# A change to a kernel

A Trainium2 kernel in Tile for eight cores. Each change is traced through the code before it is run; then its result is given, and at the end why.

## The inputs

From the reference program:

~~~python
D_MODEL = 1024
BATCH = 1
SEQ = 512
DEPTH = 2
CHUNK = 64
N_MIXERS = 2
N_A_LAYERS = (DEPTH + 1) // 2
N_B_LAYERS = DEPTH // 2
PLE_DIM = 256
FFN_HIDDEN = 2816
ML_HEADS = 4
ML_DQK = D_MODEL // 4
ML_DV = D_MODEL // 2
ML_INNER = ML_HEADS * ML_DV
ML_QK = ML_HEADS * ML_DQK
ML_CONV = 4
ML_IN_COLS = 2 * ML_QK + 2 * ML_INNER + 2 * ML_HEADS
GM_BLOCK = 128
GM_GROUPS = 8
GM_WIDTH = 2 * D_MODEL
GM_GDIM = GM_WIDTH // GM_GROUPS
DN_ALPHA = (2.0 * DEPTH) ** 0.25
DN_BETA = (8.0 * DEPTH) ** -0.25
LN_EPS = 1e-5
kernel_name = 'hybrid_mlstm_gmlp_macaron_deepnorm'
_drawn_inputs = setup_float32
def setup_float32(seed: int = 0) -> dict:
    key = jax.random.key(0)
    ks = jax.random.split(key, 32)
    nrm = lambda k, shape: jax.random.normal(k, shape, jnp.float32)
    D, F = D_MODEL, FFN_HIDDEN
    ml_b_in = 0.02 * nrm(ks[8], (N_A_LAYERS, ML_IN_COLS))
    ml_b_in = ml_b_in.at[:, -ML_HEADS:].add(jnp.linspace(3.0, 6.0, ML_HEADS, dtype=jnp.float32))
    return {
        'x': nrm(ks[0], (BATCH, SEQ, D)),
        'p': nrm(ks[1], (DEPTH, BATCH, SEQ, PLE_DIM)),
        'ln_g': 1.0 + 0.02 * nrm(ks[2], (DEPTH, 4, D)),
        'ln_b': 0.02 * nrm(ks[3], (DEPTH, 4, D)),
        'ffn1_wgu': nrm(ks[4], (DEPTH, D, 2 * F)) * D ** -0.5,
        'ffn1_wd': nrm(ks[5], (DEPTH, F, D)) * (F ** -0.5 * DN_BETA),
        'ffn2_wgu': nrm(ks[6], (DEPTH, D, 2 * F)) * D ** -0.5,
        'ffn2_wd': nrm(ks[7], (DEPTH, F, D)) * (F ** -0.5 * DN_BETA),
        'ml_w_in': nrm(ks[9], (N_A_LAYERS, D, ML_IN_COLS)) * D ** -0.5,
        'ml_b_in': ml_b_in,
        'ml_conv': nrm(ks[10], (N_A_LAYERS, ML_CONV, 2 * ML_QK)) * ML_CONV ** -0.5,
        'ml_norm_g': 1.0 + 0.02 * nrm(ks[11], (N_A_LAYERS, ML_INNER)),
        'ml_w_out': nrm(ks[12], (N_A_LAYERS, ML_INNER, D)) * (ML_INNER ** -0.5 * DN_BETA),
        'gm_w_in': nrm(ks[13], (N_B_LAYERS, D, 2 * GM_WIDTH)) * D ** -0.5,
        'gm_b_in': 0.02 * nrm(ks[14], (N_B_LAYERS, 2 * GM_WIDTH)),
        'gm_vn_g': 1.0 + 0.02 * nrm(ks[15], (N_B_LAYERS, GM_WIDTH)),
        'gm_vn_b': 0.02 * nrm(ks[16], (N_B_LAYERS, GM_WIDTH)),
        'gm_ws': nrm(ks[17], (N_B_LAYERS, GM_GROUPS, GM_BLOCK, GM_BLOCK)) * GM_BLOCK ** -0.5,
        'gm_bs': 1.0 + 0.02 * nrm(ks[18], (N_B_LAYERS, GM_GROUPS, GM_BLOCK)),
        'gm_w_out': nrm(ks[19], (N_B_LAYERS, GM_WIDTH, D)) * (GM_WIDTH ** -0.5 * DN_BETA),
        'ple_wp': nrm(ks[20], (DEPTH, PLE_DIM, D)) * (PLE_DIM ** -0.5 * DN_BETA),
        'ple_wg': nrm(ks[21], (DEPTH, D, D)) * D ** -0.5,
        'ple_bg': 0.02 * nrm(ks[22], (DEPTH, D)),
    }
def setup_float32(seed=0):
    import zlib
    import numpy as np
    out = dict(_drawn_inputs(seed))
    spreads = {}
    factors = {'ml_norm_g': 23.067,
     'gm_b_in': 7.543,
     'gm_vn_g': 37.043,
     'gm_vn_b': 39.154,
     'gm_bs': 34.094,
     'ple_bg': 24.51}
    for name, (base, spread) in spreads.items():
        noise = np.random.default_rng([zlib.crc32(name.encode()), seed]).standard_normal(out[name].shape)
        drawn = base * np.exp(spread * noise) if base else spread * noise
        out[name] = __import__('jax').numpy.asarray(drawn.astype(out[name].dtype))
    for name, factor in factors.items():
        out[name] = (out[name] * factor).astype(out[name].dtype)
    return out
def setup_inputs():
    return {k: jnp.asarray(v).astype(jnp.bfloat16) for k, v in setup_float32(0).items()}
~~~

## The kernel

This version passes the check below. Parts that the changes do not touch are left out, as marked.

~~~python
import heapq
import numpy as np
import concourse.bass as bass
from concourse import mybir
AF = mybir.ActivationFunctionType
OP = mybir.AluOpType
BF = mybir.dt.bfloat16
F32 = mybir.dt.float32
I32 = mybir.dt.int32
ET = mybir.EngineType
EIGHT = ("core_a", "core_b", "hbm")
D = 1024
FH = 2816
FS = 352
ALPHA = 4.0 ** 0.25
EPS = 1e-5
GROUP = [list(range(8))]
NQ = 4
J = 16
def input_shard_spec():
    return {
        "ffn1_wd": (None, EIGHT, None),
# ... lines 23 to 35 left out
    def __init__(self, gen, key, ready, n):
        self.gen, self.key, self.ready, self.n, self.end = gen, key, ready, n, ready
    def __lt__(self, other):
        return (self.ready, self.n) < (other.ready, other.n)
class Emitter:
    SEM = 0.13
    def __init__(self):
        self.now = 0.0
        self.free = {}
        self.heap = []
        self.n = 0
        self.cur = None
        self.fill = None
        self.idle = 0.0
        self.res = {"s": 3, "u": 3, "d": 1, "attn": 3, "dm": 2, "snd": 2}
    def take(self, tag):
        while not self.res[tag]:
            yield 0.05
        self.res[tag] -= 1
    def take_main(self, tag):
        while not self.res[tag]:
            self._jump()
        self.res[tag] -= 1
    def give(self, tag):
        self.res[tag] += 1
    def op(self, eng, dur):
        t0 = self.now if self.cur is None else self.cur.ready
        if eng == "PE":
            t0 = max(t0, self.now)
        end = max(self.free.get(eng, 0.0), t0) + dur
        self.free[eng] = end
        if eng == "PE":
            self.now = end
        if self.cur is not None:
            self.cur.end = max(self.cur.end, end)
        return end
    def start(self, gen, key=None, delay=0.0):
        self.n += 1
        heapq.heappush(self.heap, Chain(gen, key, self.now + self.SEM + delay, self.n))
# ... lines 75 to 77 left out
        ch.end = ch.ready
# ... lines 79 to 87 left out
    def tick(self):
        while self.heap and self.heap[0].ready <= self.now:
            self._step()
    def _jump(self):
        t = self.heap[0].ready
        if t > self.now:
            self.idle += t - self.now
            self.now = t
            if self.idle > 0.3 and self.fill:
                self.fill(self.idle)
                self.idle = 0.0
        self._step()
    def wait(self, key):
        self.idle = 0.0
        while any(h.key == key for h in self.heap):
            self._jump()
    def drain(self):
        while self.heap:
            self._jump()
def free_size(ap):
    n = 1
    for d in ap.shape[1:]:
        n *= d
    return n
class Modeled:
    def __init__(self, em, eng, real):
        self.em, self.eng, self.real = em, eng, real
    def __getattr__(self, name):
        f = getattr(self.real, name)
        if self.eng == "PE":
            def cost(o, a):
                return max(free_size(o) / 1950, 0.028) * (4 if len(a) > 1 and a[1].dtype == F32 else 1)
        elif self.eng == "ACT":
            def cost(o, a):
                return 0.1 + free_size(o) / 1200
        elif self.eng == "DVE":
            def cost(o, a):
                return 0.068 + free_size(o) / 960
        else:
            def cost(o, a):
                return 0.1 + free_size(o) / 500
        def call(*a, **k):
            o = k["out"] if "out" in k else a[0]
            self.em.op(self.eng, cost(o, a))
            return f(*a, **k)
        return call
def kernel(tc, ins, outs):
    nc = tc.nc
    V, S, T, G, SP = nc.vector, nc.scalar, nc.tensor, nc.gpsimd, nc.sync
    out = outs[0]
    ins = {k: v[tuple(slice(None) for _ in v.shape)] for k, v in ins.items()}
    em = Emitter()
    V, S, T, G = Modeled(em, "DVE", V), Modeled(em, "ACT", S), Modeled(em, "PE", T), Modeled(em, "Pool", G)
# ... lines 141 to 148 left out
    ):
        xT = [ap.tile([128, 8, 8, J], BF, name=f"xT{c}") for c in range(NQ)]
        rA = [ap.tile([128, 8, 8, J], BF, name=f"rA{c}") for c in range(NQ)]
        mst = [ap.tile([128, 8, 2], F32, name=f"mst{c}") for c in range(NQ)]
        gst = [ap.tile([128, 8, 2], F32, name=f"gst{c}") for c in range(NQ)]
        rP = [ap.tile([128, 8, J], BF, name=f"rP{c}") for c in range(NQ)]
        yo = ap.tile([128, 8, D], BF, name="yo")
# ... lines 156 to 158 left out
        ):
            sems = iter(cc.sems)
            def gather(dst, src, pattern):
                s = next(sems)
                inc = cc.remote_dma_broadcast_einops(dst, src, remote_sem=s, repeat=pattern)
                cc.wait_inc(s, inc, acquire=[dst])
            xin = [tp.tile([128, D], BF, name="xc")] + [yo[:, c, :] for c in range(1, NQ)]
            SP.dma_start(out=xin[0][:], in_=ins["x"][0][0:128, :])
            pid = nc.partition_id()
            head = pid // 2
            queue = []
            def wload(dst, src, paced=True):
                d = SP.dma_start(out=dst, in_=src)
                if paced and len(queue) >= 2:
                    tc.add_manual_dep(
                        d.ins, queue[-2].ins.name,
                        mybir.DependencyInfo(mybir.DependencyClass.Sync, mybir.DependencyReason.DATA),
                        reason="at most two weight loads ahead of an exchange")
                queue.append(d)
            kp = lambda a: a.rearrange("(k p) c -> p k c", p=128)
            def load_ffn(which, i, paced=True):
                wgu = wp.tile([128, 8, 2, FS], BF, name="wgu", bufs=2)
                src = ins[f"ffn{which}_wgu"][i]
                for kk in range(0, 8, 2):
                    rows = src[kk * 128:(kk + 2) * 128, :]
                    for gu in range(2):
                        wload(wgu[:, kk:kk + 2, gu, :], kp(rows[:, bass.ds(pid * FS + gu * FH, FS)]), paced)
                if not paced:
                    SP.dma_start(out=xin[1], in_=ins["x"][0][128:256, :])
                wd = wp.tile([128, 3, D], BF, name="wd", bufs=2)
                dsrc = ins[f"ffn{which}_wd"][i]
                for k in range(2):
                    wload(wd[:, k, :], dsrc[k * 128:(k + 1) * 128, :], paced)
                wload(wd[0:96, 2, :], dsrc[256:352, :], paced)
                return wgu, wd
            ffnw = {}
            ffnw[(1, 0)] = load_ffn(1, 0, paced=False)
            SP.dma_start(out=xin[2], in_=ins["x"][0][256:384, :])
            SP.dma_start(out=xin[3], in_=ins["x"][0][384:512, :])
            warm = cp.tile([1, 1], F32, name="warm")
            V.memset(warm[:], 0.0)
            S.activation(warm[:], warm[:], AF.Silu)
            xo_rows = cp.tile([64, D], BF, name="xo_rows")
            for c in range(NQ):
                nc.scalar.dma_start(out=xo_rows[c * J:(c + 1) * J, :], in_=ins["x"][0][bass.ds(pid * J + c * 128, J), :])
            rows1 = cp.tile([128, 128], BF, name="rows1")
            nc.scalar.dma_start(out=rows1[0:64, :], in_=ins["ln_g"].rearrange("i j (m p) -> (i j m) p", p=128))
            nc.scalar.dma_start(out=rows1[64:128, :], in_=ins["ln_b"].rearrange("i j (m p) -> (i j m) p", p=128))
            bin_ = ins["ml_b_in"][0]
            conv = ins["ml_conv"][0]
            rows2 = cp.tile([32, 128], BF, name="rows2")
            V.memset(rows2[:], 0.0)
            r1 = lambda a: a.rearrange("(m p) -> m p", p=128)
            for m in range(4):
                SP.dma_start(out=rows2[4 * m:4 * m + 4, :], in_=conv[0:4, bass.ds(head * 256 + (m // 2) * 1024 + (m % 2) * 128, 128)])
            SP.dma_start(out=rows2[16:18, :], in_=r1(ins["ml_norm_g"][0]))
            SP.dma_start(out=rows2[18:20, :], in_=r1(ins["gm_b_in"][0][bass.ds(pid * 256, 256)]))
            SP.dma_start(out=rows2[20:22, :], in_=r1(ins["gm_vn_g"][0]))
            SP.dma_start(out=rows2[22:24, :], in_=ins["ple_bg"])
            SP.dma_start(out=rows2[24:26, :], in_=r1(bin_[bass.ds(head * 256, 256)]))
            SP.dma_start(out=rows2[26:28, :], in_=r1(bin_[bass.ds(head * 256 + 1024, 256)]))
            SP.dma_start(out=rows2[28:30, :], in_=r1(bin_[bass.ds(pid * 256 + 4096, 256)]))
            wml = wp.tile([128, 8, 1026], BF, name="wml")
            msrc = ins["ml_w_in"][0]
            def mcol(dst, off):
                for kk in range(0, 8, 4):
                    wload(wml[:, kk:kk + 4, dst:dst + 256], kp(msrc[kk * 128:(kk + 4) * 128, bass.ds(off, 256)]), paced=False)
            mcol(0, head * 256)
            mlb = cp.tile([1, 258], BF, name="mlb")
            brow = lambda dst, off, n: SP.dma_start(out=mlb[:, dst:dst + n], in_=bin_[bass.ds(off, n)].unsqueeze(0))
            brow(0, pid * 256 + 2048, 256)
            brow(256, head + 6144, 1)
            brow(257, head + 6148, 1)
            mcol(256, head * 256 + 1024)
            with nc.allow_non_contiguous_dma(reason="two gate columns"):
                wload(wml[:, :, 1024:1025], kp(msrc[:, bass.ds(head + 6144, 1)]), paced=False)
                wload(wml[:, :, 1025:1026], kp(msrc[:, bass.ds(head + 6148, 1)]), paced=False)
            mcol(768, pid * 256 + 2048)
            mcol(512, pid * 256 + 4096)
            wmlo = wp.tile([128, 2, D], BF, name="wmlo")
            for k in range(2):
                wload(wmlo[:, k], ins["ml_w_out"][0][k * 128:(k + 1) * 128, :])
            ffnw[(2, 0)] = load_ffn(2, 0)
            def load_ple(i):
                wg = wp.tile([128, 8, 128], BF, name="wpg", bufs=2)
                wpp = wp.tile([128, 2, 128], BF, name="wpp", bufs=2)
                wload(wpp[:], kp(ins["ple_wp"][i]))
                wload(wg[:], kp(ins["ple_wg"][i]))
                return wg, wpp
            pin = []
            for i in range(2):
                t = cp.tile([128, NQ, 256], BF, name=f"pin{i}")
                wload(t[:], ins["p"][i, 0].rearrange("(c p) f -> p c f", p=128))
                pin.append(t)
            plew = [load_ple(0), load_ple(1)]
            gmv_row = cp.tile([1, 256], BF, name="gmv_row")
            SP.dma_start(out=gmv_row[:], in_=ins["gm_b_in"][0][bass.ds(pid * 256 + 2048, 256)].unsqueeze(0))
            ws_sb = cp.tile([128, 128], BF, name="ws_sb")
            SP.dma_start(out=ws_sb[:], in_=ins["gm_ws"][0, 0])
            bs_row = cp.tile([1, 128], BF, name="bs_row")
            SP.dma_start(out=bs_row[:], in_=ins["gm_bs"][0])
            vb_row = cp.tile([1, 256], BF, name="vb_row")
            SP.dma_start(out=vb_row[:], in_=ins["gm_vn_b"][0:1, :])
            btm = cp.tile([64, 256], BF, name="btm")
            for q in range(4):
                SP.dma_start(out=btm[q * J:(q + 1) * J, :], in_=ins["ln_b"][1, 3, q * 256:(q + 1) * 256].unsqueeze(0).to_broadcast([J, 256]))
            def load_gm():
                wgm = wp.tile([128, 8, 512], BF, name="wml")
                gsrc = ins["gm_w_in"][0]
                for uv in (1, 0):
                    for kk in range(0, 8, 4):
                        wload(wgm[:, kk:kk + 4, uv * 256:(uv + 1) * 256], kp(gsrc[kk * 128:(kk + 4) * 128, bass.ds(pid * 256 + uv * 2048, 256)]))
                wgmo = wp.tile([128, 2, D], BF, name="wmlo")
                for k in range(2):
                    wload(wgmo[:, k], ins["gm_w_out"][0][k * 128:(k + 1) * 128, :])
                return wgm, wgmo
            gmw = []
            ones = cp.tile([128, 128], BF, name="ones")
            V.memset(ones[:], 1.0)
            ident = cp.tile([128, 128], BF, name="ident")
            V.memset(ident[:], 1.0)
            G.affine_select(out=ident[:], in_=ident[:], pattern=[[-1, 128]], compare_op=OP.is_equal, fill=0.0, base=0, channel_multiplier=1)
            onesD = cp.tile([128, 128], BF, name="onesD")
            V.memset(onesD[:], 1.0 / D)
            onesf = cp.tile([128, 128], F32, name="onesf")
            V.memset(onesf[:], 1.0)
            zcol = cp.tile([128, 1], F32, name="zcol")
            V.memset(zcol[:], 0.0)
            triu = cp.tile([128, 128], F32, name="triu")
            V.memset(triu[:], 1.0)
            G.affine_select(out=triu[:], in_=triu[:], pattern=[[1, 128]], compare_op=OP.is_ge, fill=0.0, base=0, channel_multiplier=-1)
            big = cp.tile([128, 128], F32, name="big")
            V.memset(big[:], 0.0)
            G.affine_select(out=big[:], in_=big[:], pattern=[[1, 128]], compare_op=OP.is_ge, fill=1e30, base=0, channel_multiplier=-1)
            identf = cp.tile([128, 128], F32, name="identf")
            V.tensor_copy(identf[:], ident[:])
            def spin(n):
                t = pS.tile([128, 128], F32, name="s")
                for _ in range(n):
                    nc.tensor.matmul(t[:], ones[:], ones[:], start=True, stop=True)
            def fill(dt):
                if em.res["s"]:
                    spin(int(dt * 0.7 / 0.066))
            em.fill = fill
            x0 = [tp.tile([128, D], BF, name="xc")[:]] + [yo[:, NQ + c, :] for c in range(1, NQ)]
            x0 = [t.rearrange("p (m t) -> p m t", m=8) for t in x0]
            def load_x(c):
                em.take_main("s")
                em.take_main("s")
                t = [pS.tile([128, 4, 128], BF, name="s") for _ in range(2)]
                for m in range(8):
                    T.transpose(t[m // 4][:, m % 4], xin[c][:, m * 128:(m + 1) * 128], ident[:])
                em.tick()
                V.tensor_copy(x0[c][:, 0:4], t[0][:])
                if c:
                    S.copy(x0[c][:, 4:8], t[1][:])
                else:
                    V.tensor_copy(x0[c][:, 4:8], t[1][:])
                em.give("s")
                em.give("s")
            marks = {}
            xown = [None] * NQ
            xsend = [None] * NQ
            lnc = cp.tile([128, 128], F32, name="lnc")
            vec = cp.tile([128, 32], F32, name="vec")
            zg = cp.tile([128, 2], F32, name="zg")
            bgh = cp.tile([128, 2], F32, name="bgh")
            mhalf = cp.tile([128, 1], F32, name="mhalf")
            V.memset(mhalf[:], -0.5)
            zbh = cp.tile([128, 2], F32, name="zbh")
            dsel = cp.tile([128, J], F32, name="dsel")
            V.tensor_reduce(dsel[:], identf[:].rearrange("p (q j) -> p j q", j=J), mybir.AxisListType.X, OP.add)
            V.tensor_scalar(dsel[:], dsel[:], 9.0 / 64, None, OP.mult)
            xpad = [cp.tile([128, 4, 144], BF, name=f"xpad{q}") for q in range(2)]
            cd = cp.tile([128, 16, 128], BF, name="cd")
            pT = []
            pp = {}
            gmr = cp.tile([128, 2, 128], F32, name="gmr")
            wsT = cp.tile([128, 128], BF, name="wsT")
            def setup_own():
                yield from em.take("s")
                t = pS.tile([128, 8, 64], BF, name="s")
                for m in range(8):
                    T.transpose(t[:, m], xo_rows[:, m * 128:(m + 1) * 128], ident[0:64, 0:64])
                yield
                for c in range(NQ):
                    xo = tp.tile([128, 8, J], F32, name=f"xo{c}")
                    V.tensor_copy(xo[:], t[:, :, c * J:(c + 1) * J])
                    xown[c] = xo
                em.give("s")
                yield from em.take("s")
                t = pS.tile([128, 128], BF, name="s")
                T.transpose(t[:], rows1[:], ident[:])
                yield
                V.tensor_scalar(lnc[:, 0:64], t[:, 0:64], 0.375, None, OP.mult)
                V.tensor_copy(lnc[:, 64:128], t[:, 64:128])
                em.give("s")
            def setup_vec():
                yield from em.take("s")
                t = pS.tile([128, 32], BF, name="s")
                T.transpose(t[:], rows2[:], ident[0:32, 0:32])
                yield
                V.tensor_copy(vec[:], t[:])
                em.give("s")
                V.tensor_scalar(zg[:], vec[:, 16:18], 0.5 * 512 ** 0.5, None, OP.mult)
                V.tensor_scalar(vec[:, 20:22], vec[:, 20:22], 2048 ** 0.5, None, OP.mult)
                V.tensor_scalar(bgh[:], vec[:, 22:24], 0.5, None, OP.mult)
                V.tensor_scalar(zbh[:], vec[:, 28:30], 0.5, None, OP.mult)
                em.start(setup_conv(), key="conv")
            def setup_conv():
                for k in range(16):
                    E = G if k % 3 == 2 else V
                    E.tensor_scalar(cd[:, k], ident[:], vec[:, k:k + 1], None, OP.mult)
                    yield 0.2
            def setup_gm():
                for t in xpad:
                    G.memset(t[:], 0.0)
                yield from em.take("s")
                t = pS.tile([128, 128], BF, name="s")
# ... lines 378 to 384 left out
                t = pS.tile([1, 128], F32, name="s")
                T.matmul(t[:], ones[:, 0:1], wsT[:], start=True, stop=True)
                yield
                w1 = cp.tile([1, 128], F32, name="w1")
                V.tensor_copy(w1[:], t[:])
                em.give("s")
                vbf = cp.tile([1, 256], F32, name="vbf")
                V.tensor_copy(vbf[:], vb_row[:])
                bsf = cp.tile([1, 128], F32, name="bsf")
# ... lines 394 to 396 left out
                t = pS.tile([128, 2, 128], F32, name="s")
# ... lines 398 to 403 left out
            def setup_ple(i):
                pT = cp.tile([128, 2, 512], BF, name="pT")
                for c in range(NQ):
                    yield from em.take("s")
                    ps = pS.tile([128, 2, 128], BF, name="s")
# ... lines 409 to 415 left out
                ps = pS.tile([128, 512], F32, name="s")
# ... lines 417 to 419 left out
                t = cp.tile([128, 512], F32, name=f"pp{i}")
# ... lines 421 to 423 left out
            def rsqrt(va, w):
                sd = tp.tile([128, w], F32, name=f"sd{w}", bufs=4)
                V.tensor_scalar(sd[:].bitcast(I32), va.bitcast(I32), -0.5, 1597463007.0, OP.mult, OP.add)
                yield
                q = tp.tile([128, w], F32, name=f"rq{w}", bufs=4)
# ... lines 429 to 432 left out
                r = tp.tile([128, w], F32, name=f"rr{w}", bufs=4)
# ... lines 434 to 438 left out
            def ln(c, i, j, z, zs):
                yield from em.take("s")
                st = pS.tile([128, 2, J], F32, name="s")
# ... lines 442 to 444 left out
                va = tp.tile([128, J], F32, name="va", bufs=4)
                S.activation(va[:], st[:, 0], AF.Square)
                mu = st[:, 0].unsqueeze(1).to_broadcast([128, 8, J])
                if i == 1 and j == 3:
                    return (yield from ln_last(c, z, st, va, mu))
                yield
                V.scalar_tensor_tensor(va[:], st[:, 1], EPS, va[:], OP.add, OP.subtract)
                y = tp.tile([128, 8, J], F32, name="y", bufs=4)
                yield
                V.tensor_scalar(va[:], va[:], EPS, None, OP.max)
                V.tensor_tensor(y[:], z[:], mu, OP.subtract)
                em.give("s")
                col = (i * 4 + j) * 8
                g = lnc[:, col:col + 8].unsqueeze(2).to_broadcast([128, 8, J])
                b = lnc[:, 64 + col:64 + col + 8].unsqueeze(2).to_broadcast([128, 8, J])
                t_y = em.cur.end
                em.cur.end = em.cur.ready + 0.08
                yield
                done = []
                em.start(scale_y(y, g, done), delay=t_y - em.cur.ready)
                rs = yield from rsqrt(va[:], J)
                while not done:
                    yield 0.05
                V.tensor_tensor(y[:], y[:], rs[:].unsqueeze(1).to_broadcast([128, 8, J]), OP.mult)
                yield
                xs = tp.tile([128, 8, J], BF, name=f"xs{c}")
                V.tensor_tensor(xs[:], y[:], b, OP.add)
                xsend[c] = xs
                xn = tp.tile([128, 8, J], F32, name=f"xo{c}")
                G.tensor_tensor(xn[:], y[:], b, OP.add)
                xown[c] = xn
            def scale_y(y, g, done):
                yield
                G.tensor_tensor(y[:], y[:], g, OP.mult)
                done.append(1)
            def ln_last(c, z, st, va, mu):
                y = tp.tile([128, 8, J], F32, name="y", bufs=4)
                V.tensor_tensor(y[:], z[:], mu, OP.subtract)
                yield
                col = (4 + 3) * 8
                g = lnc[:, col:col + 8].unsqueeze(2).to_broadcast([128, 8, J])
                V.scalar_tensor_tensor(va[:], st[:, 1], EPS, va[:], OP.add, OP.subtract)
                em.give("s")
                yg = xpad[c % 2][:, :, 0:128].rearrange("p q (h f) -> p q h f", h=2)[:, :, :, 0:J]
                V.tensor_tensor(yg, y[:].rearrange("p (q h) j -> p q h j", q=4), g.rearrange("p (q h) j -> p q h j", q=4), OP.mult)
                yield
                rsd = tp.tile([128, 1], F32, name="rsd", bufs=4)
                junk = tp.tile([128, J], F32, name="rsj")
                V.scalar_tensor_tensor(junk[:], va[:], EPS, dsel[:], OP.max, OP.mult, accum_out=rsd[:])
                yield from em.take("s")
                ps = pS.tile([64, 2, 128], F32, name="s")
                xp = xpad[c % 2][:].rearrange("p q e -> p (q e)")
                for h in range(2):
                    for q in range(4):
                        u = (2 * q + h) * 64
                        T.matmul(ps[:, h], xp[:, u:u + 64], ident[:], start=q == 0, stop=q == 3)
                G.tensor_tensor(rsd[0:64], rsd[0:64], mhalf[0:64], OP.pow)
                yield 0.1
                return rsd, ps
            def zstats(z):
                zs = tp.tile([128, 8, 2, J], BF, name="zs", bufs=4)
                S.activation(zs[:, :, 1, :], z[:], AF.Square)
                V.tensor_copy(zs[:, :, 0, :], z[:])
                return zs
            def spread(c):
                gather(xT[c][:].rearrange("p r m j -> p r (m j)"), xsend[c][:].rearrange("p m j -> p (m j)"), "R p f -> S p R f")
            def reduce_ln(c, i, j, scale, pd):
                yield from em.take("snd")
                snd = tp.tile([128, 2, 8, 4, J], BF, name="snd", bufs=2)
                V.tensor_copy(snd[:, 0].rearrange("p s m j -> p m s j"), pd[0][:])
                S.copy(snd[:, 1].rearrange("p s m j -> p m s j"), pd[1][:])
                em.give("d")
                s = next(sems)
                inc = cc.remote_dma_broadcast_einops(
                    rA[c][:].rearrange("p r (q m) j -> p r q (m j)", q=2), snd[:].rearrange("p q r m j -> p q r (m j)"),
                    remote_sem=s, rearrange="R p q S f -> S p R q f")
                cc.wait_inc(s, inc, acquire=[rA[c][:]])
                em.give("snd")
                ax = tp.tile([128, 8, J], F32, name="ax", bufs=4)
                G.tensor_scalar(ax[:], xown[c][:], ALPHA, None, OP.mult)
                yield 1.6
                yield from em.take("s")
                ps = pS.tile([128, 8, J], F32, name="s")
# ... lines 528 to 530 left out
                z = tp.tile([128, 8, J], F32, name="z", bufs=4)
                h = V.scalar_tensor_tensor(z[:], ps[:], scale, ax[:], OP.mult, OP.add)
                if (c, i, j) == (3, 1, 2):
                    marks["z"] = h
                em.give("s")
                yield
# ... lines 537 to 539 left out
            def chain(c, i, j, scale, pd):
                yield from reduce_ln(c, i, j, scale, pd)
                spread(c)
                yield 1.5
            def chain_ple(c, i, pd, scale):
# ... lines 545 to 550 left out
                ps = pS.tile([128, 128], F32, name="s")
                for k in range(8):
                    T.matmul(ps[:].rearrange("p (r j) -> p r j", r=8), wg[:, k, :], xk(c, k), start=k == 0, stop=k == 7)
                yield
                th = tp.tile([128, 128], F32, name="pth", bufs=4)
                S.activation(th[:], ps[:], AF.Tanh, scale=0.5, bias=bgh[:, i:i + 1])
                em.give("s")
                yield
                gp = tp.tile([128, 8, J], BF, name="pgp", bufs=4)
                while i not in pp:
                    yield 0.1
                V.scalar_tensor_tensor(gp[:].rearrange("p r j -> p (r j)"), th[:], 1.0, pp[i][:, c * 128:(c + 1) * 128], OP.add, OP.mult)
                yield
                s = next(sems)
                inc = cc.remote_dma_broadcast_einops(rP[c][:], gp[:], remote_sem=s, rearrange="R p S f -> S p R f")
                cc.wait_inc(s, inc, acquire=[rP[c][:]])
                yield 0.8
                z = tp.tile([128, 8, J], F32, name="z", bufs=4)
                yield
                h = V.scalar_tensor_tensor(z[:], xown[c][:], ALPHA, rP[c][:], OP.mult, OP.add)
                if (c, i) == (3, 1):
                    marks["p"] = h
                yield
                zs = zstats(z)
                yield
                fin = yield from ln(c, i, 3, z, zs)
                if i == 0:
                    spread(c)
                    yield 1.5
                else:
                    rsd, ps = fin
                    ys = tp.tile([64, 256], BF, name="ys")
                    V.scalar_tensor_tensor(ys[:], ps[:].rearrange("p h f -> p (h f)"), rsd[0:64], btm[:], OP.mult, OP.add)
                    em.give("s")
                    dst = yo[0:64, 2 * c:2 * c + 2, :].rearrange("p a (b f) -> p (a b) f", f=256)
                    gather(dst, ys[:], "R p f -> S p R f")
                    yield 1.0
                    after = {0: "z", 1: "p"}.get(c)
                    while after and after not in marks:
                        yield 0.2
                    for q in range(4):
                        d = (nc.scalar if c == 3 and q % 2 else SP).dma_start(out=out[0][c * 128:(c + 1) * 128, q * 256:(q + 1) * 256].rearrange("(r j) f -> j r f", j=J), in_=dst[q * J:(q + 1) * J])
                        if after and q == 0:
                            tc.add_manual_dep(
                                d.ins, marks[after].ins.name,
                                mybir.DependencyInfo(mybir.DependencyClass.Sync, mybir.DependencyReason.DATA),
                                reason="the last quarter's exchanges come first")
            def down(w, hid, ksz, c):
                em.take_main("d")
                pd = [pD.tile([128, 4, 8, J], F32, name=f"d{q}") for q in range(2)]
                for k, sz in enumerate(ksz):
                    em.wait(("h", c, k))
                    for m in range(8):
                        T.matmul(pd[m // 4][:, m % 4].rearrange("p r j -> p (r j)"), w[0:sz, k, m * 128:(m + 1) * 128], hid[0:sz, k, :], start=k == 0 and m % 4 == 0, stop=k == len(ksz) - 1 and m % 4 == 3)
                    em.tick()
                return pd
            def xk(c, k, first=False):
                if first:
                    return x0[c][:, k, :]
                return xT[c][:, :, k, :]
            def ffn(c, w, first, outer=False, mid=None, tanh=False):
                wgu, wd = w
                hid = tp.tile([128, 3, 128], BF, name="hid", bufs=3)
                def act(ps, mt, sz):
                    sg = tp.tile([128, 128], BF, name="sg", bufs=3)
                    if tanh:
                        th = tp.tile([128, 128], F32, name="fth", bufs=3)
                        S.activation(th[0:sz], ps[0:sz, 0], AF.Tanh, scale=0.5)
                        yield
                        V.scalar_tensor_tensor(sg[0:sz], th[0:sz], 1.0, ps[0:sz, 0], OP.add, OP.mult)
                    else:
                        S.activation(sg[0:sz], ps[0:sz, 0], AF.Silu)
                    yield
                    V.tensor_tensor(hid[0:sz, mt, :], sg[0:sz], ps[0:sz, 1], OP.mult)
                    em.give("u")
                tiles = list(enumerate((128, 128, 96)))
                if outer:
                    pss = []
                    for _ in tiles:
                        em.take_main("u")
                        pss.append(pU.tile([128, 2, 128], F32, name="u"))
                    for kk in range(0, 8, 2):
                        for mt, sz in tiles:
                            for gu in range(2):
                                for k in (kk, kk + 1):
                                    T.matmul(pss[mt][0:sz, gu], wgu[:, k, gu, mt * 128:mt * 128 + sz], xk(c, k, first), start=k == 0 and gu == 0, stop=k == 7 and gu == 1)
                        em.tick()
                    for mt, sz in tiles:
                        em.start(act(pss[mt], mt, sz), key=("h", c, mt))
                else:
                    for mt, sz in tiles:
                        em.take_main("u")
                        ps = pU.tile([128, 2, 128], F32, name="u")
                        for gu in range(2):
                            o = ps[0:sz, gu]
                            for k in range(8):
                                T.matmul(o if first else o.rearrange("p (r j) -> p r j", r=8), wgu[:, k, gu, mt * 128:mt * 128 + sz], xk(c, k, first), start=k == 0, stop=k == 7)
                            em.tick()
                        em.start(act(ps, mt, sz), key=("h", c, mt))
# ... lines 650 to 652 left out
            qk = ap.tile([128, 4, 3 + 512], BF, name="qk")
            G.memset(qk[:, :, 0:3], 0.0)
            qkT = ap.tile([128, 4, 512], BF, name="qkT")
            vml = ap.tile([128, NQ, 257], BF, name="vml")
            V.memset(vml[:, :, 256:257], 1.0)
            acol = ap.tile([128, NQ], F32, name="acol")
            carry = {}
            convd = set()
            def token_runs(c):
                t = tp.tile([128, 8, 128], BF, name="xc")
                V.tensor_copy(t[:].rearrange("p m (r j) -> p m r j", r=8), xT[c][:].rearrange("p r m j -> p m r j"))
                return t
            def ml_gates(c, gt, box):
                f, ig = gt[:, 1:2], gt[:, 0:1]
                tiny = lambda n, w=1: tp.tile([128, w], F32, name=n, bufs=4)
# ... lines 668 to 698 left out
                nb = tp.tile([128, 2, 128], F32, name="nb")
                V.tensor_scalar(nb[:, 0], lf[:].to_broadcast([128, 128]), -1.0, None, OP.mult)
                V.tensor_copy(nb[:, 1], ig.to_broadcast([128, 128]))
                yield from em.take("s")
                gp = pS.tile([128, 132], F32, name="s")
# ... lines 704 to 706 left out
                T.matmul(gp[:, 0:128], nb[:, 0], triu[:], start=True, stop=False)
                T.matmul(gp[:, 0:128], nb[:, 1], identf[:], start=False, stop=True)
                F = tp.tile([128, 2], F32, name="gF")
                yield
                V.tensor_copy(F[:], gp[:, 128:130])
                V.tensor_tensor(acol[:, c:c + 1], ig, F[:, 0:1], OP.subtract)
                yield
                while c and c - 1 not in carry:
                    yield 0.1
                Mb = tp.tile([128, 128], F32, name="Mb")
                if c:
# ... lines 718 to 721 left out
                    yield
                V.tensor_tensor_scan(Mb[:], zcol[:].to_broadcast([128, 128]), gp[:, 0:128], m0[:] if c else 0.0, OP.add, OP.max)
                em.give("s")
                carry[c] = Mb[:, 127:128], F[:, 1:2]
                yield
                Mm = tp.tile([128, 128], F32, name="Mm")
                V.tensor_tensor(Mm[:], Mb[:], big[:], OP.add)
                junk = tp.tile([128, 128], F32, name="junk", bufs=1)
                ec = tiny("ec")
                V.scalar_tensor_tensor(junk[:], Mb[:], 1.0, identf[:], OP.mult, OP.mult, accum_out=ec[:])
                yield
                V.tensor_tensor(ec[:], ec[:], F[:, 0:1], OP.add)
                yield from em.take("dm")
                dm = tp.tile([128, NQ, 128], F32, name="dm", bufs=2)
                for s in range(c + 1):
                    S.activation(dm[:, s], Mm[:] if s == c else Mb[:], AF.Exp, bias=acol[:, s:s + 1], scale=-1.0)
                S.activation(ec[:], ec[:], AF.Exp, scale=-1.0)
                yield
                box.update(dm=dm, em=ec)
            def ml_proj(c, box):
                xc = token_runs(c)
                def qk_act(ps, q0):
                    for m in (q0, q0 + 1):
                        S.activation(qk[:, m, 3 + c * 128:3 + c * 128 + 128], ps[:, m - q0], AF.Identity, bias=vec[:, 24 + m:25 + m])
                    em.give("u")
                    yield
                def proj_qk(q0):
                    em.take_main("u")
                    ps = pU.tile([128, 2, 128], F32, name="u")
                    for m in (q0, q0 + 1):
                        for k in range(8):
                            T.matmul(ps[:, m - q0].rearrange("p (r j) -> p r j", r=8), wml[:, k, m * 128:(m + 1) * 128], xk(c, k), start=k == 0, stop=k == 7)
                        em.tick()
                    em.start(qk_act(ps, q0), key=("h", c))
                def conv_act(ps, q0, cc_):
                    th = tp.tile([128, 2, 128], F32, name="cth")
                    S.activation(th[:], ps[:], AF.Tanh, scale=0.5)
                    yield
                    V.scalar_tensor_tensor(qkT[:, q0:q0 + 2, cc_ * 128:(cc_ + 1) * 128], th[:], 1.0, ps[:], OP.add, OP.mult)
                    em.give("u")
                    yield
                    convd.add((c, q0))
                def conv_pe(q0):
                    em.take_main("u")
                    ps = pU.tile([128, 2, 128], F32, name="u")
                    for m in (q0, q0 + 1):
                        for t in range(4):
                            T.matmul(ps[:, m - q0], cd[:, 4 * m + t], qk[:, m, t + c * 128:t + c * 128 + 128], start=t == 0, stop=t == 3)
                    em.tick()
                    em.start(conv_act(ps, q0, c), key=("cv", c))
                em.wait("vec")
                def z_act(ps):
                    th = tp.tile([128, 2, 128], BF, name="zth")
                    for m in range(2):
                        S.activation(th[:, m], ps[:, m], AF.Tanh, scale=0.5, bias=zbh[:, m:m + 1])
                    em.give("u")
                    yield
                    for m in range(2):
                        V.tensor_scalar(gz[:, m], th[:, m], 1.0, zg[:, m:m + 1], OP.add, OP.mult)
                proj_qk(0)
                em.take_main("u")
                ps = pU.tile([128, 258], F32, name="u")
# ... lines 784 to 787 left out
                gt = tp.tile([128, 2], F32, name="gt")
# ... lines 789 to 793 left out
                gz = tp.tile([128, 2, 128], BF, name="gz", bufs=4)
                em.take_main("u")
                ps = pU.tile([128, 2, 128], F32, name="u")
# ... lines 797 to 806 left out
            def ml_attn(c, box, i, j):
# ... lines 808 to 811 left out
                ps = pS.tile([128, NQ, 128], F32, name="s")
# ... lines 813 to 817 left out
                pt = tp.tile([128, NQ, 128], BF, name="pt", bufs=3)
# ... lines 819 to 823 left out
                num = pU.tile([128, 257], F32, name="u")
# ... lines 825 to 827 left out
                tiny = lambda n, w=1: tp.tile([128, w], F32, name=n, bufs=4)
                rc, s2 = tiny("rc"), tiny("s2", 2)
                jk = tp.tile([128, 256], F32, name="jk", bufs=1)
                nums = tp.tile([128, 256], F32, name="nums", bufs=3)
# ... lines 832 to 843 left out
                sm = tiny("sm", 2)
                V.tensor_tensor(sm[:].unsqueeze(1), mst[c][:, bass.ds(head * 2, 1), :], mst[c][:, bass.ds(head * 2 + 1, 1), :], OP.add)
                yield
                va = tiny("mva")
# ... lines 848 to 858 left out
                hn = tp.tile([128, 256], BF, name="hn", bufs=3)
# ... lines 860 to 863 left out
                tps = pS.tile([128, 2, 128], BF, name="s")
# ... lines 865 to 867 left out
                hid = tp.tile([128, 2, 128], BF, name="mhid", bufs=3)
# ... lines 869 to 872 left out
                pd = [pD.tile([128, 4, 8, J], F32, name=f"d{q}") for q in range(2)]
                for k in range(2):
                    for m in range(8):
                        T.matmul(pd[m // 4][:, m % 4].rearrange("p r j -> p (r j)"), wmlo[:, k, m * 128:(m + 1) * 128], hid[:, k, :], start=k == 0 and m % 4 == 0, stop=k == 1 and m % 4 == 3)
                yield
                em.give("attn")
                yield from chain(c, i, j, 1.0, pd)
            def gm_proj(c, box):
                wgm = gmw[0]
                xc = token_runs(c)
                stt = tp.tile([128, 2], F32, name="gms")
                uT = tp.tile([128, 2, 128], BF, name="uT", bufs=4)
                em.take_main("u")
                ups = pU.tile([128, 2, 128], F32, name="u")
                def u_part(m):
                    for k in range(8):
                        T.matmul(ups[:, m].rearrange("p (r j) -> p r j", r=8), wgm[:, k, m * 128:(m + 1) * 128], xk(c, k), start=k == 0, stop=k == 7)
                    em.tick()
                u_part(0)
                em.take_main("u")
                ps = pU.tile([128, 256], F32, name="u")
# ... lines 894 to 897 left out
                v = tp.tile([128, 256], F32, name="gv", bufs=4)
# ... lines 899 to 901 left out
                jk = tp.tile([128, 256], F32, name="jk", bufs=1)
# ... lines 903 to 908 left out
            def gm_mix(c, box, i, j):
# ... lines 910 to 912 left out
                sm = tp.tile([128, 2], F32, name="gsm", bufs=3)
                V.tensor_reduce(sm[:], gst[c][:].rearrange("p r f -> p f r"), mybir.AxisListType.X, OP.add)
                yield
                va = tp.tile([128, 1], F32, name="gva", bufs=3)
# ... lines 917 to 925 left out
                vh = tp.tile([128, 256], BF, name="vh", bufs=3)
# ... lines 927 to 929 left out
                ps = pS.tile([128, 2, 128], F32, name="s")
                for m in range(2):
                    T.matmul(ps[:, m], vh[:, m * 128:(m + 1) * 128], wsT[:], start=True, stop=True)
                yield
                gs = tp.tile([128, 2, 128], F32, name="gs", bufs=3)
                hid = tp.tile([128, 2, 128], BF, name="mhid", bufs=3)
                for m in range(2):
                    V.scalar_tensor_tensor(gs[:, m], ps[:, m], vec[:, 20 + m:21 + m], gmr[:, m], OP.mult, OP.add)
                em.give("s")
                yield
                V.tensor_tensor(hid[:], gs[:], uT[:], OP.mult)
                yield
                yield from em.take("d")
                pd = [pD.tile([128, 4, 8, J], F32, name=f"d{q}") for q in range(2)]
                for k in range(2):
                    for m in range(8):
                        T.matmul(pd[m // 4][:, m % 4].rearrange("p r j -> p (r j)"), wgmo[:, k, m * 128:(m + 1) * 128], hid[:, k, :], start=k == 0 and m % 4 == 0, stop=k == 1 and m % 4 == 3)
                yield
                yield from chain(c, i, j, 1.0, pd)
            table = [AF.Silu]
            def preload(f):
                table[0] = f
                S.activation(warm[:], warm[:], f)
            def run(stage, c):
                i, what = divmod(stage, 3)
                if what == 0:
                    if stage == 0 and c == 0:
                        em.start(setup_own(), key="own", delay=3.0)
                    half = table[0] != AF.Silu
                    pd = ffn(c, ffnw[(1, i)], i == 0, tanh=half, outer=i == 0 and c == 0, mid=(lambda: load_x(c + 1)) if i == 0 and c + 1 < NQ else None)
                    if stage == 0 and c == 0:
                        em.wait("own")
                    em.start(chain(c, i, 0, 0.25 if half else 0.5, pd), key=c)
                    if c == 2:
                        preload(AF.Gelu if i else AF.Exp)
                    if stage == 0 and c == 1:
                        em.start(setup_vec(), key="vec", delay=1.0)
                    if stage == 0 and c == 3:
                        ffnw[(1, 1)] = load_ffn(1, 1)
                elif stage == 1:
                    box = {}
                    ml_proj(c, box)
                    em.start(ml_attn(c, box, i, 1), key=c)
                    if c == 3:
                        em.start(late_loads(), delay=3.0)
                elif stage == 4:
                    box = {}
                    gm_proj(c, box)
                    if c == 3:
                        preload(AF.Silu)
                    em.start(gm_mix(c, box, i, 1), key=c)
                else:
                    half = table[0] != AF.Silu
                    pd = ffn(c, ffnw[(2, i)], False, tanh=half)
                    em.start(chain_ple(c, i, pd, 0.25 if half else 0.5), key=c)
                    if i == 0 and c == 3:
                        preload(AF.Silu)
                        ffnw[(2, 1)] = load_ffn(2, 1)
                        em.start(setup_ple(1))
            def late_loads():
                em.start(setup_ple(0))
                while done[3] < 2 or any(h.key == 3 for h in em.heap):
                    yield 0.5
                gmw.extend(load_gm())
                em.start(setup_gm(), key="gm", delay=4.0)
            def ready(c):
                st = done[c]
                if st >= 6 or any(h.key == c for h in em.heap):
                    return False
                if st < 2 and c and done[c - 1] <= st:
                    return False
                if st == 4 and (not gmw or any(h.key == "gm" for h in em.heap)):
                    return False
                return (1 + st % 3 // 2, st // 3) in ffnw if st % 3 != 1 else True
            done = [0] * NQ
            spin(25)
            load_x(0)
            spin(15)
# ... lines 1008 to 1018 left out
~~~

## The check

Each version is built for the chip and then run in the instruction-level simulator with its race detector on. The run must end, and the outputs must be finite and agree with the reference within bounds. A version can fail by a data race, a semaphore race, a deadlock, NaN or inf, wrong values, a read of memory that it has not written, or a refusal by the build. The simulator fills memory that was never written with NaN and refuses most reads of bytes that still belong to an earlier tile. Tile gives a tile its slot at its first write; tiles of one tag take their slots in the order in which the code first writes them, while other ready work may be reordered; a deadlock over slots is found when the kernel is built. The race detector takes semaphore waits and drains, with what follows from them, as order. Queue order serves between TensorE's matmuls and transposes, except in the row-tile case below; on another engine it does not order a compute instruction's write after an earlier compute instruction's read, whatever the distance. It also counts as data races, when nothing orders them, two engines on one PSUM bank and 32-partition quadrant, reads included; two matmuls from different row tiles of one tiling mode into one bank and quadrant; and two Pool instructions in which different Q7 cores both read or both write the same 16 partitions, the cores being counted from each operand's start partition. A wait on an engine's compute instruction covers its earlier compute instructions. Most reads of SBUF or PSUM bytes last written under another tensor's name are refused, padding included.

## Change 1, to the kernel above

~~~diff
--- before.py
+++ after.py
@@ -260,8 +260,7 @@
             vb_row = cp.tile([1, 256], BF, name="vb_row")
             SP.dma_start(out=vb_row[:], in_=ins["gm_vn_b"][0:1, :])
             btm = cp.tile([64, 256], BF, name="btm")
-            for q in range(4):
-                SP.dma_start(out=btm[q * J:(q + 1) * J, :], in_=ins["ln_b"][1, 3, q * 256:(q + 1) * 256].unsqueeze(0).to_broadcast([J, 256]))
+            SP.dma_start(out=btm[:].rearrange("(j q) f -> j q f", q=4), in_=ins["ln_b"][1, 3].rearrange("(q f) -> q f", q=4).unsqueeze(0).to_broadcast([J, 4, 256]))
             def load_gm():
                 wgm = wp.tile([128, 8, 512], BF, name="wml")
                 gsrc = ins["gm_w_in"][0]
@@ -327,9 +326,9 @@
             V.memset(mhalf[:], -0.5)
             zbh = cp.tile([128, 2], F32, name="zbh")
             dsel = cp.tile([128, J], F32, name="dsel")
-            V.tensor_reduce(dsel[:], identf[:].rearrange("p (q j) -> p j q", j=J), mybir.AxisListType.X, OP.add)
+            V.tensor_reduce(dsel[:], identf[:, 0:64].rearrange("p (j q) -> p j q", q=4), mybir.AxisListType.X, OP.add)
             V.tensor_scalar(dsel[:], dsel[:], 9.0 / 64, None, OP.mult)
-            xpad = [cp.tile([128, 4, 144], BF, name=f"xpad{q}") for q in range(2)]
+            xpad = [cp.tile([128, 4, 129], BF, name=f"xpad{q}") for q in range(2)]
             cd = cp.tile([128, 16, 128], BF, name="cd")
             pT = []
             pp = {}
@@ -485,7 +484,7 @@
                 g = lnc[:, col:col + 8].unsqueeze(2).to_broadcast([128, 8, J])
                 V.scalar_tensor_tensor(va[:], st[:, 1], EPS, va[:], OP.add, OP.subtract)
                 em.give("s")
-                yg = xpad[c % 2][:, :, 0:128].rearrange("p q (h f) -> p q h f", h=2)[:, :, :, 0:J]
+                yg = xpad[c % 2][:, :, 0:128].rearrange("p q (h j x) -> p q h j x", h=2, x=4)[:, :, :, :, 0]
                 V.tensor_tensor(yg, y[:].rearrange("p (q h) j -> p q h j", q=4), g.rearrange("p (q h) j -> p q h j", q=4), OP.mult)
                 yield
                 rsd = tp.tile([128, 1], F32, name="rsd", bufs=4)
@@ -588,13 +587,12 @@
                     after = {0: "z", 1: "p"}.get(c)
                     while after and after not in marks:
                         yield 0.2
-                    for q in range(4):
-                        d = (nc.scalar if c == 3 and q % 2 else SP).dma_start(out=out[0][c * 128:(c + 1) * 128, q * 256:(q + 1) * 256].rearrange("(r j) f -> j r f", j=J), in_=dst[q * J:(q + 1) * J])
-                        if after and q == 0:
-                            tc.add_manual_dep(
-                                d.ins, marks[after].ins.name,
-                                mybir.DependencyInfo(mybir.DependencyClass.Sync, mybir.DependencyReason.DATA),
-                                reason="the last quarter's exchanges come first")
+                    d = SP.dma_start(out=out[0][c * 128:(c + 1) * 128, :].rearrange("(r j) (q f) -> (j q) r f", j=J, q=4), in_=dst)
+                    if after:
+                        tc.add_manual_dep(
+                            d.ins, marks[after].ins.name,
+                            mybir.DependencyInfo(mybir.DependencyClass.Sync, mybir.DependencyReason.DATA),
+                            reason="the last quarter's exchanges come first")
             def down(w, hid, ksz, c):
                 em.take_main("d")
                 pd = [pD.tile([128, 4, 8, J], F32, name=f"d{q}") for q in range(2)]
~~~

### Trace

1. The hunks, in order.
   - `btm`: four loads of 16 partitions become one SP load through `btm[:].rearrange("(j q) f -> j q f", q=4)`. The row order changes from 16q+j to 4j+q.
   - `dsel`: the selector is now reduced from `identf[:, 0:64]`, grouped as (j q).
   - `xpad`: the row length goes from 144 to 129.
   - `yg`: the tokens are written at step 4 instead of step 1.
   - Store: four DMAs, some issued on ACT, become one SP DMA per quarter. The manual dependency now sits on that one DMA.

2. `xpad` geometry: does each 64-column window hold exactly its own data?
   - The write goes to flat position 129q + 64h + 4j. The window starts at `u = (2 * q + h) * 64` = 128q + 64h, so the data sits at window column q + 4j.
   - q=0, h=0: columns 0, 4, ..., 60.
   - q=1, h=1: u=192, data at 193, 197, ..., 253, which is columns 1 to 61.
   - q=3, h=1: u=448, data at 451, ..., 511, which is columns 3 to 63.
   - Neighbours: (2,1) ends at 258+64+60=382, below 384 where window (3,0) starts. (3,0) ends at 387+60=447, below 448. No window holds foreign data.
   - The last window ends at 512, inside 4*129=516.
   - The four q matmuls of one h therefore fill rows 4j+q of `ps[:, h]` and add zero elsewhere.

3. Who writes the zeros between the data? `for t in xpad: G.memset(t[:], 0.0)` in `setup_gm` covers the whole tile under its own name. Stage 4 waits for key "gm" in `ready`. Quarters 0 and 2 share a tile, as do 1 and 3, and both write the same positions, so the gaps stay zero. Tile orders the rewrite after the earlier matmul reads.

4. Operand legality of `yg`: the partition dim comes first, then steps 129, 64 and 4 with counts 4, 2 and 16. All the free steps lie within the 516-element row. It is a bf16 write into SBUF at 2-byte addresses, and the element-alignment rule holds. Its shape [128,4,2,16] matches the y and g views. The matmul operand is still a contiguous 64-column slice.

5. `dsel`: for p < 64, `identf[:, 0:64]` as (j q) gives 1 at j = p // 4. For p >= 64 the row is zero.
   - `rsd[4j+q]` becomes 9/64 times the variance of token j. p=0 gives token 0, p=30 gives token 7 and p=63 gives token 15.
   - This matches the row order of step 2.
   - Rows 64 to 127 hold 0, but the pow runs only on `rsd[0:64]`, so a zero never reaches it.
   - The factor 9/64 still cancels the 0.375 folded into `lnc`.

6. Store: `dst` is `yo[0:64, 2c:2c+2, :]` viewed as [64, 8, 256].
   - On DRAM, j steps 1024 and q steps 256 with count 4, so (j q) merges into one step of 256 with count 64. r steps 16384.
   - Row 4j+q from core r lands at token 16r+j, features 256q onward. Row 63 of r=7 gives token 127, features 768 to 1023.
   - The SBUF side carries its partitions in dim 0 alone. Each quarter covers its 128 output rows once.
   - The manual dependency was on the q=0 store and is now on the only store, with the same source mark. `while after and after not in marks` still guards it, so no new cycle appears. The gather into `dst` and its wait are unchanged.

7. `btm` load: does the new destination name the intended bytes?
   - `btm` is [64, 256] bf16. The view has dim 0 = j with a step of four rows and count 16, dim 1 = q with a step of one row (256 elements) and count 4, then f with step 1 and count 256.
   - The source is [16, 4, 256] with steps 0, 256 and 1. The source's j step of 0 and q step of 256 do not merge, and the three dims remain when the two sides are paired.
   - Dim 1 therefore steps whole partitions in a non-leading dim on the SBUF side.
   - The Trainium skill's DMA page says of exactly this form that it builds and runs but mis-addresses: the partition comes from dim 0 only, and later steps run inside that partition's row. It exempts a destination walked through a DGE shape register. No printed line sets one up, and the shape here is constant.

8. Following that rule by hand.
   - j=0: q=0 writes partition 0, elements 0 to 255. q=1, 2, 3 write partition 0, elements 256 to 1023, past the 512-byte row of `btm` into whatever lies behind it.
   - j=7 does the same on partition 28, and j=15 on partition 60.
   - Partitions 1, 2, 3, 5, ..., 63 of `btm`, 48 of the 64, receive nothing. The removed loop reached them as `btm[q * J:(q + 1) * J, :]`, each DMA with partitions in dim 0 only.
   - No other printed line writes `btm`.

9. The read: `V.scalar_tensor_tensor(ys[:], ps[...], rsd[0:64], btm[:], OP.mult, OP.add)` takes all 64 partitions of `btm` as the addend, for every quarter. Under the rule of step 7, 48 rows are bytes never written under `btm`'s name, which the simulator fills with NaN. The overrun also puts 1536 bytes per touched partition on neighbouring tiles in `cp`. The allocation order is not computed, so which tiles are hit stays open.

10. Could the later dim still count as a move between partitions? A flat reading of the same pattern gives partition 4j+q, and then rows 0 to 63 hold `ln_b[1, 3]` segment q in the order the rest of the change expects. The SBUF page names that flat reading as one the chip does not follow. If the run resolves DMA patterns flat, this load is correct and the whole change is consistent. This is the only uncertainty of weight.

11. Left-out lines: those of `setup_gm` beyond the memset, `chain_ple` and `reduce_ln` touch none of the altered shapes in their printed parts. The rest cannot be checked here.

12. Weighing: the window arithmetic, the selector, the zero gaps and the store's order all close. The single fault is the partition-stepping second dim of the `btm` load, which by the skill leaves 48 partitions unwritten and overruns the row. It would be met as a read of unwritten or overwritten memory, ahead of any comparison of values. The forecast is such a read, with a substantial chance of a pass if the pattern is resolved flat.

Verdict before the run: it reads memory that it has not written, or goes out of bounds (chance of passing: 45 in 100).

### Result

The version read memory that it had not written, or went out of bounds.

~~~text
concourse.bass_interp.WorkerFailure: Worker process crashed during simulation: 1 (exit code 1), 2 (exit code 1), 3 (exit code 1), 4 (exit code 1), 5 (exit code 1), 6 (exit code 1), 7 (exit code 1), 8 (exit code 1)
Worker 1 raised ValueError: btm_241: access pattern [[1024, 16], [1, 1024]] at element offset 0, with 2-byte elements, spans bytes [0, 2048) of each partition, counted from the tensor's first byte there, but the tensor's bytes there are [0, 512). On trn2 a run past the end does not wrap into the next partition: it lands on whatever is allocated after the tensor in the same one. Keep the access inside the tensor, or allocate one tensor that covers the whole range
(The other workers' errors are in this exception's `raised`, and on stderr.)
~~~

## Trying a fix

Steps 7 and 8 found it: `[[1024, 16], [1, 1024]]` is the `btm` load's destination, q and f merged, and bytes [0, 2048) against [0, 512) are step 8's overrun. A repair must keep row order 4j+q with partitions only in dim 0: one load per j.

~~~diff
--- before.py
+++ after.py
@@ -261,5 +261,6 @@
             SP.dma_start(out=vb_row[:], in_=ins["gm_vn_b"][0:1, :])
             btm = cp.tile([64, 256], BF, name="btm")
-            SP.dma_start(out=btm[:].rearrange("(j q) f -> j q f", q=4), in_=ins["ln_b"][1, 3].rearrange("(q f) -> q f", q=4).unsqueeze(0).to_broadcast([J, 4, 256]))
+            for j in range(J):
+                SP.dma_start(out=btm[4 * j:4 * j + 4, :], in_=ins["ln_b"][1, 3].rearrange("(q f) -> q f", q=4))
             def load_gm():
                 wgm = wp.tile([128, 8, 512], BF, name="wml")
~~~

Each load writes four whole rows, q = 0 to 3, and 16 loads fill partitions 0 to 63 once, inside the 512-byte row. The row order matches `dsel`, the windows and the store, whose SBUF side has partitions in dim 0. The new risk is 16 small loads in place of one, and a fault in the merged store or the 129-element rows that the first error hid. Both check out by hand, so a pass is likely. Chance of passing: 88 in 100.

The patched version passed the check.

The pass confirms that the `btm` fault is cured with no added wait, and that the patched version holds together with the `xpad`, `dsel` and store hunks. It does not prove any of those hunks alone, and the patched version was not run on a chip. Given up is the merging of the `btm` load: sixteen loads stand where the kernel before the change had four.

## Why change 1 failed

The deciding rule stands in the Trainium skill's DMA page: an SBUF side takes its partitions from dim 0 alone, and a run past the row's end stays in its partition. The message states the second half. Before the change, each load named a plain slice of `btm` with its partitions in dim 0. A chip would be harmed: by the same page, measured on trn2, such a DMA runs and writes unrelated SBUF bytes.

The trace in hindsight. The forecast's verdict was right. Step 7 decided it, finding that dim 1 "steps whole partitions in a non-leading dim", and steps 8 and 9 recount correctly. Step 7's "the three dims remain" is false: q and f are contiguous on both sides, and the printed pattern has merged them into one run. The same bytes are named, so the conclusion holds. One detail of the forecast is false: step 12 expected "a read of unwritten or overwritten memory", but the printed error is the out-of-bounds access of the `btm` DMA itself. The result settles step 10's doubt: the simulator does not resolve the pattern flat. Step 9 left the neighbouring tiles open, and the run stopped without showing them. Step 11 is false about `chain_ple`: its printed part holds the changed store pattern and the read of `btm` in the new row order; steps 6 and 9 had checked both. Step 3 leans on the printed memset in `setup_gm`, part of which is left out; the run of the patched version met no fault there.

To carry over. When the SBUF side of a DMA is a rearranged view, as when several DMAs on partition slices are merged, check that only dim 0 steps partitions and that the later dims stay within one partition's bytes of the tile. A destination walked through a DGE shape register is exempt from the first point.
